# A change to a kernel

A Trainium2 kernel in raw Bass. Each change is traced through the code before it is run; then its result is given, and at the end why.

## The inputs

From the reference program:

~~~python
D_MODEL = 1024
BATCH = 1
SEQ = 256
DEPTH = 2
GRID_W = 64
CTX_LEN = 256
QBLK = 128
EPS = 1e-6
NEG_INF = -1e30
ROPE_DIM = 64
ROPE_BASE = 10000.0
N_MOD = 9
FFN_DIM = 2816
FFN_RES = 0.5
N_BRANCH = 3
DIFF_D = 64
DIFF_HEADS = D_MODEL // (2 * DIFF_D)
DIFF_V = 2 * DIFF_D
WIN_HEAD_DIM = 64
WIN_Q_HEADS = D_MODEL // WIN_HEAD_DIM
WIN_KV_HEADS = WIN_Q_HEADS // 4
WIN_GROUP = WIN_Q_HEADS // WIN_KV_HEADS
WINDOW = 128
WIN_SCALE = WIN_HEAD_DIM ** -0.5
MLA_HEADS = D_MODEL // 128
MLA_Q_RANK = 384
MLA_KV_RANK = 256
MLA_NOPE = 128
MLA_ROPE = ROPE_DIM
MLA_V = 128
MLA_SCALE = (MLA_NOPE + MLA_ROPE) ** -0.5
MIX_SPLITS = (
    DIFF_HEADS * 2 * DIFF_D,
    DIFF_HEADS * 2 * DIFF_D,
    DIFF_HEADS * DIFF_V,
    WIN_Q_HEADS * WIN_HEAD_DIM,
    WIN_KV_HEADS * WIN_HEAD_DIM,
    WIN_KV_HEADS * WIN_HEAD_DIM,
    MLA_Q_RANK,
    MLA_KV_RANK,
    MLA_ROPE,
    N_BRANCH * D_MODEL,
)
MIX_IN = sum(MIX_SPLITS)
_drawn_inputs = setup_inputs
def setup_inputs(seed: int = 0) -> dict:
    key = jax.random.key(seed)
    ks = jax.random.split(key, 19)
    nrm = lambda k, shape, scale: scale * jax.random.normal(k, shape, jnp.float32)
    return {
        'x': nrm(ks[0], (BATCH, SEQ, D_MODEL), 1.0),
        'c': nrm(ks[1], (BATCH, D_MODEL), 1.0),
        'ctx': nrm(ks[2], (BATCH, CTX_LEN, D_MODEL), 1.0),
        'c_ctx': nrm(ks[3], (D_MODEL,), 1.0),
        'ada_w': nrm(ks[4], (DEPTH, D_MODEL, N_MOD * D_MODEL), 0.3 * D_MODEL ** -0.5),
        'ada_b': nrm(ks[5], (DEPTH, N_MOD * D_MODEL), 0.02),
        'norm_g': 1.0 + nrm(ks[6], (DEPTH, 6, D_MODEL), 0.02),
        'ffn_w_in': nrm(ks[7], (DEPTH, 2, D_MODEL, 2 * FFN_DIM), D_MODEL ** -0.5),
        'ffn_w_out': nrm(ks[8], (DEPTH, 2, FFN_DIM, D_MODEL), FFN_DIM ** -0.5),
        'mix_w_in': nrm(ks[9], (DEPTH, D_MODEL, MIX_IN), D_MODEL ** -0.5),
        'diff_lambda': nrm(ks[10], (DEPTH, 4, DIFF_D), 0.1),
        'diff_subln_g': 1.0 + nrm(ks[11], (DEPTH, DIFF_V), 0.02),
        'win_sink': nrm(ks[12], (DEPTH, WIN_Q_HEADS), 0.5),
        'mla_q_norm_g': 1.0 + nrm(ks[13], (DEPTH, MLA_Q_RANK), 0.02),
        'mla_kv_norm_g': 1.0 + nrm(ks[14], (DEPTH, MLA_KV_RANK), 0.02),
        'mla_w_uq': nrm(ks[15], (DEPTH, MLA_Q_RANK, MLA_HEADS * (MLA_NOPE + MLA_ROPE)), MLA_Q_RANK ** -0.5),
        'mla_w_ukv': nrm(ks[16], (DEPTH, MLA_KV_RANK, MLA_HEADS * (MLA_NOPE + MLA_V)), MLA_KV_RANK ** -0.5),
        'branch_w': nrm(ks[17], (DEPTH, N_BRANCH, D_MODEL, D_MODEL), D_MODEL ** -0.5),
        'mix_w_out': nrm(ks[18], (DEPTH, D_MODEL, D_MODEL), D_MODEL ** -0.5),
    }
def setup_inputs(seed=0):
    import zlib
    import numpy as np
    out = dict(_drawn_inputs(seed))
    spreads = {}
    factors = {'norm_g': 5.389,
     'diff_lambda': 5.383,
     'diff_subln_g': 8.0,
     'win_sink': 8.0,
     'mla_q_norm_g': 8.0,
     'mla_kv_norm_g': 8.0}
    for name, (base, spread) in spreads.items():
        noise = np.random.default_rng([zlib.crc32(name.encode()), seed]).standard_normal(out[name].shape)
        drawn = base * np.exp(spread * noise) if base else spread * noise
        out[name] = jnp.asarray(drawn.astype(out[name].dtype))
    for name, factor in factors.items():
        out[name] = (out[name] * factor).astype(out[name].dtype)
    return out
~~~

## The kernel

This version passes the check below. Parts that the changes do not touch are left out, as marked.

~~~python
import itertools
from contextlib import ExitStack
import numpy as np
import concourse.bass as bass
from concourse import mybir
F32 = mybir.dt.float32
F32R = mybir.dt.float32r
ALU = mybir.AluOpType
ACT = mybir.ActivationFunctionType
AX_X = mybir.AxisListType.X
PAGE = 2048
P = 128
D = 1024
KC = D // P
S = 256
T = 512
# ... lines 17 to 20 left out
GRID_W = 64
# ... lines 22 to 32 left out
RAW = 4
SPLIT = 2
BANKS = 2
SCORE, TURN, OUT = 2, 6, 7
TOKEN_BANKS = {("v_b", 0): [2, 3], ("v_a", 0): [4, 5, 2, 3], ("v_b", 1): [4, 5], ("v_a", 1): [2, 3, 4, 5],
               ("uv", 0): [2, 3, 4, 5, 6, 7, 4, 5]}
STAT = 6
# ... lines 40 to 45 stand in the diff
ADA_PAIR = 2
PAIRS = KC // ADA_PAIR
PAIR = ADA_PAIR * P
GROUPED = 32
# ... lines 50 to 52 left out
class Idx:
    def __init__(self, c, step, i):
        self.c, self.step, self.i = c, step, i
    def plus(self, k):
        return Idx(self.c + k, self.step, self.i)
    def val(self, extra=0):
        if isinstance(self.i, int):
            return self.c + self.i * self.step + extra
        return self.i * self.step + (self.c + extra)
    def ring(self, size):
        if isinstance(self.i, int):
            return (self.c + self.i * self.step) % size
        assert self.step % size == 0
        return self.c % size
    def lap(self, size, extra=0):
        if isinstance(self.i, int):
# ... lines 69 to 74 stand in the diff
    eng.wait_ge(sem, value)
class Fixed:
    def __init__(self, bank_, laps):
        self.bank_, self.laps = bank_, laps
    def ring(self, size):
        return self.bank_
    def lap(self, size, extra=0):
        return self.laps + extra
class Phase:
# ... lines 84 to 90 stand in the diff
        self.per_tile, self.dst, self.cols, self.x, self.kpg = per_tile, dst, cols, x, kpg
        self.mode, self.blocks, self.nq, self.r, self.inside = mode, blocks, nq, r, inside
# ... lines 93 to 98 stand in the diff
def share(ph, ticks):
    parts = [3] + [1] * (2 * ph.steps)
    whole, so_far, out = sum(parts), 0, []
    for part in parts:
# ... lines 103 to 118 left out
def make_plan():
    plan = []
    def add(kind, layer, **kw):
        plan.append(Phase(kind, layer=layer, **kw))
        return plan[-1]
# ... lines 124 to 130 left out
    def row_norm(layer, post, pre):
# ... lines 132 to 135 left out
        else:
# ... lines 137 to 145 stand in the diff
        (0, 2): [(0, 8), (1, 0), (1, 1), (1, 2)],
# ... lines 147 to 149 left out
    for layer in range(LAYERS):
        last = layer == LAYERS - 1
        nq = S if last else T
        def ffn(sub, tokens, post, pre, head=None):
            made = vectors[(layer, sub)]
# ... lines 155 to 161 stand in the diff
                first = HEAD
            add("ffn_in", layer, sub=sub, tokens=tokens, first=first, iters=(2 * FC - first) // 4, groups=4, tiles=4,
                vectors=made,
                adds={"ghi": FC - first // 2, "glo": FC - first // 2, "made": sum(m % 3 > 0 for _, m in made)})
# ... lines 166 to 169 left out
            kw = dict(src="ffn_out", sub=sub, tokens=tokens, groups=12, tiles=4, per_tile=3)
# ... lines 171 to 174 left out
        for half in range(2):
            products = (
# ... lines 177 to 218 left out
        kw = dict(src="wo", sub=1, tokens=nq, iters=2, groups=4, tiles=4, adds={"sq": KC, "acc": KC})
        if last:
            add("rows", layer, src="wo_rows", sub=1, x="m", kpg=2, iters=2, groups=KC // 2, adds={"rsq": 4})
            row_norm(layer, (layer, 1), (layer, 2))
            ffn(2, nq, (layer, 2), None)
        else:
# ... lines 225 to 234 stand in the diff
            for tile, b in enumerate(ph.banks):
                ph.bank_used.append(token_tiles.get(b, 0))
                token_tiles[b] = at.get("vk", 0) + tile + 1
        pairs += ph.groups * ph.iters if ph.tiles == 2 * ph.groups else 0
# ... lines 239 to 260 left out
    for ph in plan:
        if ph.inside:
            ph.ticks = share(ph, sum(ticks_of(g) for g in ph.inside))
    insiders = {id(g) for ph in plan for g in (*ph.inside, *ph.products)}
    for ph in plan:
        ph.overlapped = id(ph) in insiders
    products = [ph for ph in plan if ph.iters]
# ... lines 268 to 276 stand in the diff
            return ctx.enter_context(nc.sbuf_tensor(name, shape, dt))
# ... lines 278 to 282 left out
        raw = sb("raw", [P, RAW, GROUP])
        whi = sb("whi", [P, SPLIT, GROUP], F32R)
        wlo = sb("wlo", [P, SPLIT, GROUP], F32R)
# ... lines 286 to 316 left out
        def at(name, shape, offset, dt=F32):
            assert offset + int(np.prod(shape[1:])) * 4 <= arena_bytes, name
            return nc.alloc_sbuf_tensor_at(name, shape, dt, offset=arena_at + offset)
        KB = 1024
# ... lines 321 to 325 left out
        glo = at("glo", [P, FC, T], FC * T * 4, F32R)
# ... lines 327 to 332 stand in the diff
        yahi = at("yahi", [P, 8, T], 16 * KB, F32R)
# ... lines 334 to 353 left out
        mlo = at("mlo", [P, KC, T], 72 * KB, F32R)
# ... lines 355 to 369 left out
        ps = ctx.enter_context(nc.psum_tensor("ps", [P, 8, 512], F32))
        def sem(name):
            return ctx.enter_context(nc.semaphore(name))
        raw_loaded = [sem(f"raw_loaded{s}") for s in range(RAW)]
# ... lines 374 to 384 left out
        c_row_loaded = sem("c_row_loaded")
# ... lines 386 to 391 stand in the diff
        ident_loaded = sem("ident_loaded")
# ... lines 393 to 397 left out
        done = {name: sem(f"{name}_done") for name in (
            "ghi", "glo", "gated", "xsq", "xsum", "sq", "acc", "stat", "inv", "x", "scaled", "xhi",
            "xlo", "rope", "m", "mhi", "mlo", "vk", "lsq", "lstat", "lln", "linv", "lvar", "lt", "lhi", "llo",
            "score", "bias", "exp", "prob", "turned", "pt", "pv", "yraw", "ysq", "yln", "yinv", "yfactor",
            "rsq", "rsum", "rln", "rinv", "xnew", "xnsq", "xs", "xt", "xma", "xmd", "xout", "xturn", "xtok",
            "yscaled", "yturned", "yback", "yhi", "ylo", "ybhi", "yblo", "ln", "refined", "made")}
# ... lines 404 to 416 left out
        block = ctx.enter_context(nc.Block())
# ... lines 418 to 424 stand in the diff
            for i in range(first):
                body(i)
            if ph.iters - first - last > 1:
                with eng.Fori(first, ph.iters - last) as i:
# ... lines 429 to 434 left out
        def base(ph, name):
            return ph.at.get(name, 0)
# ... lines 437 to 444 left out
        def source(ph, i, j):
# ... lines 446 to 454 left out
            if ph.src == "ffn_out":
                tile, part = divmod(j, 3)
                n = GROUP if part < 2 else (FC - 16) * P
                return pick(w[ph.sub // 2], i * 4 + (ph.first + tile))[:, part * GROUP:part * GROUP + n], n
# ... lines 459 to 464 stand in the diff
            elif ph.src == "ffn_out":
# ... lines 466 to 483 left out
        def chunk(t, c, tokens):
            if isinstance(c.i, int):
                return t[:, c.val(), 0:tokens]
            return t[:, bass.ds(c.val(), 1), 0:tokens].rearrange("p o n -> p (o n)")
# ... lines 488 to 494 stand in the diff
            t = {"q": qk_a[:, 0:8, :], "k": qk_a[:, 8:16, :], "qk": qk_a, "q_b": q_b, "k_b": k_b, "qr": qr}[ph.dst]
            if isinstance(i, int):
# ... lines 497 to 508 left out
        products = work[:, 4:8, :].rearrange("p (s c) n -> p s (c n)", s=2)
# ... lines 510 to 520 left out
        def x_rows(b, first=0, last=KC):
# ... lines 522 to 528 left out
        def scale_or_gate(eng, l, m):
            sub, part = divmod(m, 3)
# ... lines 531 to 556 left out
        def of_c(t, ph, b):
            pair, half = divmod(b, ph.nq // S)
# ... lines 559 to 569 left out
        def act_attention(act, ph):
            units, nq, many, l = ph.units, ph.nq, turns(ph), ph.layer
# ... lines 572 to 641 left out
        def dve_attention(dve, ph, step):
# ... lines 643 to 674 left out
            def squares(b):
                dve.wait_ge(done["yraw"], base(ph, "yraw") + b + 1)
                for t in range(rows):
                    part = yraw[:, b % 2, t * P:(t + 1) * P]
# ... lines 679 to 718 left out
        def pe_attention(pe, ph):
            units, many = ph.units, turns(ph)
# ... lines 721 to 729 left out
            def scores(u):
# ... lines 731 to 739 left out
                for n in range(2):
                    o = ps[:, SCORE + 2 * e + n, 0:nk]
                    half = slice(64 * n, 64 * n + 64)
# ... lines 743 to 748 left out
                if ph.mode == "b" and kc == 0:
                    other = (1 - qt) * P
# ... lines 751 to 809 left out
        def pool_attention(pool, ph):
            nq = ph.nq
            yield
            for s in range(ph.steps):
                for b in ended(ph, s - 4):
                    pool.wait_ge(done["yfactor"], base(ph, "yfactor") + b + 1)
                    rows = nq // P
                    part = yraw[:, b % 2, 0:nq].rearrange("p (t c) -> p t c", t=rows)
                    factors = yfac[:, b % 2, 0:rows].unsqueeze(2).to_broadcast([P, rows, P])
                    pool.tensor_tensor(part, part, factors, ALU.mult).then_inc(done["yscaled"], 1)
                yield
                for b in ended(ph, s - 6):
                    pool.wait_ge(done["yhi"], base(ph, "yhi") + b + 1)
                    pool.tensor_tensor(yalo[:, b, 0:nq], ya[:, b, 0:nq], yahi[:, b, 0:nq].bitcast(F32),
                                       ALU.subtract).then_inc(done["ylo"], 1)
                yield
        @block.sync
        def _(sp):
            sp.dma_start(cvec[:, :, :], io["cvec"]).then_inc(c_loaded, 16)
            sp.dma_start(c_row[0:1, :], io["c_rows"]).then_inc(c_row_loaded, 16)
            sp.dma_start(ident[:, :], io["ident"]).then_inc(ident_loaded, 16)
            for b in range(BATCHES):
                some = slice(b * KC // BATCHES, (b + 1) * KC // BATCHES)
                sp.dma_start(x[:, some, :], io["x"][:, some, :]).then_inc(x_loaded[b], 16)
            for j in range(OPENED):
                sp.dma_start(raw[:, j, :], io["ffn_in"][0][0][j]).then_inc(raw_loaded[j], 16)
            sp.dma_start(ada_b[:, :, :, :, :], io["ada_b"]).then_inc(biases_loaded, 16)
            sp.dma_start(norm_g[:, :, :, :, :], io["norm_g"]).then_inc(biases_loaded, 16)
# ... lines 838 to 841 left out
            sp.wait_ge(silu_rows_made, 2)
            sp.dma_start(silu_rows, c_row[0:1, :]).then_inc(silu_rows_stored, 16)
            def group_loads(ph, i):
# ... lines 845 to 859 stand in the diff
                some = slice(h * T, (h + 1) * T)
                sp.wait_ge(done["xout"], n + 1)
                sp.dma_start(out[b * P:(b + 1) * P, some], y_rows[:, b, some]).then_inc(stored, 16)
            sp.wait_ge(stored, 16 * 4)
        @block.gpsimd
        def _(pool):
            def add_square(n, number, cols):
                pool.wait_ge(done["sq"], n.val(1))
                wait(pool, done["acc"], n.val())
# ... lines 869 to 876 stand in the diff
            def gate_as_rows(ph):
                n = ph.src == "out_rows"
                column = mods[:, ph.layer, 3 * ph.sub + 2, :, 0]
# ... lines 880 to 888 left out
            def load_ada(block):
                index = block.val()
# ... lines 891 to 911 left out
            def cosine(ph, i, j):
# ... lines 913 to 915 left out
                wait(pool, done["rope"], r.val(-1))
# ... lines 917 to 931 left out
            for dst, name in small:
                pool.dma_start(dst[tuple([slice(None)] * len(dst.shape))], io[name]).then_inc(consts_loaded, 16)
# ... lines 934 to 938 left out
            for ph in plan:
                if ph.kind == "ffn_in" and ph.vectors:
                    feed_modulation_vectors(ph)
                if ph.kind == "norm":
# ... lines 943 to 948 stand in the diff
                    gate_as_rows(ph)
                if ph.src == "wo" and ph.fresh:
                    pool.wait_ge(done["m"], base(ph, "m"))
                    pool.dma_start(x[:, :, 0:ph.tokens], x_kept[:, :, 0:ph.tokens]).then_inc(x_back, 16)
                if ph.kind == "y" and not ph.overlapped:
                    if ph.fresh:
                        wait(pool, done["stat"], base(ph, "stat"))
                        wait(pool, done["rope"], base(ph, "rope"))
# ... lines 957 to 983 left out
        def _(act):
            steps = 0
            table = [None]
            def use_table(name):
                if table[0] != name:
# ... lines 989 to 999 stand in the diff
                act.wait_ge(done[name], stat)
# ... lines 1001 to 1005 left out
            def high(ph, c):
# ... lines 1007 to 1009 left out
            def before_tiles(ph):
                for b in range(BANKS):
                    act.wait_ge(bank_free[b], tiles_before(ph, b))
                if ph.kind == "rope":
                    wait(act, done["m"], base(ph, "m"))
            def act_tile(ph, i, j):
# ... lines 1016 to 1020 left out
                free = bank_free[n.ring(BANKS)]
                if ph.tiles == 2 * ph.groups and j % 2 == 0:
                    act.wait_ge(first_done, Idx(ph.half + j // 2, ph.groups, i).val(1))
# ... lines 1024 to 1068 left out
            def latents_high(ph):
                for tile in range(HEAD):
                    yield
                    c = {2: 0, 3: 1, 4: 2, 5: 3, 6: 4}.get(tile)
                    if c is not None:
                        tk = ph.tokens if c < QC else T
                        act.wait_ge(done["lt"], base(ph, "lt") + c + 1)
                        act.activation(lhi[:, c, 0:tk], lat[:, c, 0:tk], ACT.Copy).then_inc(done["lhi"], 1)
# ... lines 1077 to 1088 left out
            def output_tile(ph, i, j):
                n, c = bank(ph, i, j), ph.first + i * ph.tiles + j
                act.wait_ge(group_used, last_group(ph, i, j).val(1))
                wait(act, done["acc"], Idx(base(ph, "sq") + j, ph.tiles, i).val(-1))
                act.activation(tmp[:, j % 2, ph.span], ps[:, n.ring(BANKS), ph.span], ACT.Square)\
                   .then_inc(done["sq"], 1)
                for s in streams(ph.span):
                    last = act.activation(work[:, c, sl(s)], ps[:, n.ring(BANKS), sl(s)], ACT.Identity,
                                          scale=mods[:, ph.layer, 3 * ph.sub + 2, c, s:s + 1])
                last.then_inc(bank_free[n.ring(BANKS)], 1)
            def output_tiles(ph):
# ... lines 1100 to 1106 stand in the diff
                output_tile(ph, i, j)
                yield
            def token_tiles(ph, i):
                dst = {"v_a": v_a, "v_b": v_b, "uv": v_c}[ph.src]
                act.wait_ge(group_used, last_group(ph, i, 0).val(1))
                for t in token_blocks(ph):
                    act.activation(dst[:, t, i * ph.cols:(i + 1) * ph.cols],
                                   ps[:, token_bank(ph, i, t), 0:ph.cols], ACT.Copy).then_inc(done["vk"], 1)
            def row_squares(ph, h):
                act.wait_ge(group_used, last_group(ph, h, 0).val(1))
# ... lines 1117 to 1123 left out
            def rows_modulated(ph, pair):
                l, sub = ph.pre
# ... lines 1126 to 1130 left out
            def rows_high(ph, pair):
# ... lines 1132 to 1134 left out
                act.activation(xhi[:, some, 0:S], modulated[:, some, :], ACT.Copy).then_inc(done["xhi"], 2)
# ... lines 1136 to 1151 left out
            def act_products(ph):
                if ph.kind == "y":
                    yield from output_tiles(ph)
# ... lines 1155 to 1161 stand in the diff
                if ph.kind == "v":
# ... lines 1163 to 1166 left out
            def normed_high(ph, c):
                l, sub = ph.pre
# ... lines 1169 to 1220 left out
            for ph in plan:
# ... lines 1222 to 1228 left out
                elif ph.kind == "ffn_in":
# ... lines 1230 to 1236 stand in the diff
                            a, b = bank(ph, i, 2 * j), bank(ph, i, 2 * j + 1)
                            act.wait_ge(group_used, last_group(ph, i, 2 * j).val(1))
                            act.activation(tmp[:, 0, 0:tk], ps[:, a.ring(BANKS), 0:tk], ACT.Silu)\
                               .then_inc(bank_free[a.ring(BANKS)], 1)
                            act.wait_ge(bank_free[b.ring(BANKS)], b.lap(BANKS, 1))
# ... lines 1242 to 1248 left out
                elif ph.kind == "y":
# ... lines 1250 to 1254 left out
                    if ph.src == "ffn_out":
                        act.wait_ge(done["glo"], base(ph, "glo"))
# ... lines 1257 to 1264 stand in the diff
                        body(i)
                elif ph.kind in ("rope", "plain") and not ph.overlapped:
                    def body(i, ph=ph):
                        for j in range(ph.tiles):
                            for half in act_tile(ph, i, j):
                                pass
                    before_tiles(ph)
                    run(act, ph, body)
# ... lines 1273 to 1279 stand in the diff
                    if ph.x == "g":
# ... lines 1281 to 1287 stand in the diff
                elif ph.kind == "rownorm":
# ... lines 1289 to 1295 left out
                elif ph.kind == "gate" and not ph.overlapped:
                    act.wait_ge(done["yraw"], base(ph, "yraw"))
                    act.wait_ge(group_used, ph.g)
                    for j in range(ph.tiles):
                        for h, half in enumerate(act_tile(ph, 0, j)):
                            for c in (4 * j + 2 * h, 4 * j + 2 * h + 1):
                                act.activation(ybhi[:, c, 0:tk], yb[:, c, 0:tk], ACT.Copy).then_inc(done["ybhi"], 1)
# ... lines 1303 to 1311 left out
        @block.vector
# ... lines 1313 to 1323 stand in the diff
                steps += 1
                dve.wait_ge(dve_step, steps)
            def low(ph, c):
                tk = ph.tokens
                dve.wait_ge(done["mhi"], base(ph, "mhi") + c + 1)
                dve.scalar_tensor_tensor(mlo[:, c, 0:tk], merged[:, c, 0:tk], 0.5, mhi[:, c, 0:tk].bitcast(F32),
                                         ALU.mult, ALU.subtract).then_inc(done["mlo"], 1)
            def dve_tile(ph, i, j):
# ... lines 1332 to 1339 left out
                free = bank_free[n.ring(BANKS)]
                if ph.kind == "rope":
# ... lines 1342 to 1344 left out
                    dve.wait_ge(free, n.lap(BANKS, 1))
                    step(dve.stream_shuffle(b, a, [(m + 16) % 32 for m in range(32)]))
                    step(dve.tensor_tensor(b, b, sin[:, :], ALU.mult))
                    dve.wait_ge(rope_mul, r.val(1))
# ... lines 1349 to 1371 left out
            def latents_scaled(ph):
# ... lines 1373 to 1381 left out
                def low(c):
# ... lines 1383 to 1483 left out
            def residual_ready(ph):
                l, sub = ph.post
# ... lines 1486 to 1488 left out
            def scaled(ph, c):
                l, sub = ph.pre
# ... lines 1491 to 1495 left out
            def normed_low(ph, c):
                l, sub = ph.pre
# ... lines 1498 to 1503 left out
            def residual_added(ph, b):
                many = [P, KC // BATCHES, S]
                dve.tensor_tensor(batch(work, ph, b), batch(work, ph, b),
                                  inv[:, ph.span].unsqueeze(1).to_broadcast(many), ALU.mult).then_inc(done["gated"], 1)
# ... lines 1508 to 1510 left out
            def squares_summed(ph, b):
                dve.wait_ge(done["xsq"], base(ph, "xsq") + b + 1)
# ... lines 1513 to 1521 stand in the diff
                residual_ready(ph)
# ... lines 1523 to 1562 left out
            def rows_modulated(ph, pair):
                l, sub = ph.pre
# ... lines 1565 to 1622 left out
            def finish_vectors(ph):
# ... lines 1624 to 1626 left out
                span = slice(2 * (FIRST_ADA * KC + first), 2 * (FIRST_ADA * KC + last))
# ... lines 1628 to 1634 left out
            for ph in plan:
# ... lines 1636 to 1641 left out
                    dve_opening(ph)
# ... lines 1643 to 1649 stand in the diff
                                split_lo(g.plus(1))
                            split_lo(g.plus(2))
                            dve.wait_ge(bank_free[a.ring(BANKS)], a.lap(BANKS, 1))
                            dve.wait_ge(group_used, last_group(ph, i, 2 * j + 1).val(1))
                            dve.tensor_tensor(tmp[:, 1, 0:tk], tmp[:, 0, 0:tk], ps[:, b.ring(BANKS), 0:tk],
                                              ALU.mult).then_inc(bank_free[b.ring(BANKS)], 1)
                            for n in range(count // 2):
                                ada_block(Idx(first + j * count // 2 + n, count, i))
                            dve.wait_ge(done["ghi"], p.val(1))
                            c = Idx(ph.first // 2 + j, 2, i)
                            dve.tensor_tensor(chunk(glo, c, tk), tmp[:, 1, 0:tk], chunk(ghi, c, tk).bitcast(F32),
                                              ALU.subtract).then_inc(done["glo"], 1)
# ... lines 1662 to 1682 left out
                    finish_vectors(ph)
# ... lines 1684 to 1690 stand in the diff
                        for l in range(LAYERS):
                            step(dve.scalar_tensor_tensor(lam[:, l:l + 1], elam[:, l, 1:2], lambda_init[l],
                                                          elam[:, l, 0:1], ALU.subtract, ALU.subtract))
# ... lines 1694 to 1704 left out
                        finish_vectors(ph)
# ... lines 1706 to 1716 stand in the diff
                                    step(row_gated(ph, 0, b))
# ... lines 1718 to 1722 left out
                elif ph.kind == "gate" and not ph.overlapped:
                    for j in range(ph.tiles):
                        for h, half in enumerate(dve_tile(ph, 0, j)):
                            for c in (4 * j + 2 * h, 4 * j + 2 * h + 1):
                                dve.wait_ge(done["ybhi"], base(ph, "ybhi") + c + 1)
                                dve.tensor_tensor(yblo[:, c, 0:tk], yb[:, c, 0:tk], ybhi[:, c, 0:tk].bitcast(F32),
                                                  ALU.subtract).then_inc(done["yblo"], 1)
# ... lines 1730 to 1740 left out
        def _(pe):
            def mod_rows_made(n):
# ... lines 1743 to 1745 left out
                many = P // GROUPED
# ... lines 1747 to 1791 left out
            def group_pieces(ph, j):
                if ph.src == "ffn_out":
                    tile, part = divmod(j, 3)
# ... lines 1795 to 1800 left out
            def moving(ph, tile):
# ... lines 1802 to 1809 left out
                if ph.src == "uk":
# ... lines 1811 to 1818 stand in the diff
                    n = bank(ph, i, tile)
                    if start:
                        wait(pe, bank_free[n.ring(BANKS)], n.lap(BANKS))
# ... lines 1822 to 1826 left out
                            pe.wait_ge(done[ready], base(ph, ready) - chunks + first + c + 1)
# ... lines 1828 to 1842 stand in the diff
                last.then_inc(group_used, 1)
                yield
            def lat_sums(ph):
                parts = [(0, QC, ph.tokens), (QC, KVC, T)]
                for t, (first, count, tk) in enumerate(parts):
                    n = bank(ph, 0, t)
                    wait(pe, bank_free[n.ring(BANKS)], n.lap(BANKS))
# ... lines 1850 to 1855 left out
            def pe_tiles(region):
                for ph in region.inside:
                    if ph.kind == "latnorm":
                        yield from lat_sums(ph)
                    else:
                        for i in range(ph.iters):
# ... lines 1862 to 1868 stand in the diff
                pe.wait_ge(hi_ready, g.val(1))
# ... lines 1870 to 1876 stand in the diff
                        o = ps[:, token_bank(ph, i, t), 0:ph.cols]
                        for c in range(ph.kpg):
# ... lines 1879 to 1886 left out
                            else:
                                pe.matmul(o, hi[:, kc, tokens], whi[:, s, cols], start=j == 0 and c == 0,
                                          stop=False)
                                pe.matmul(o, lo[:, kc, tokens], whi[:, s, cols], start=False, stop=False)
# ... lines 1891 to 1903 stand in the diff
                        for c in range(ph.kpg):
                            kc = j * ph.kpg + c
                            if i == 0 and b == 0 and not low:
# ... lines 1907 to 1914 left out
                last.then_inc(group_used, 1)
# ... lines 1916 to 1923 left out
            def x_turned(ph, k):
                wait(pe, done["xtok"], k - 1)
# ... lines 1926 to 1935 left out
            def pe_norm(ph):
                def total(parts):
# ... lines 1938 to 2013 left out
def layout(x, c, ctx, c_ctx, ada_w, ada_b, norm_g, ffn_w_in, ffn_w_out, mix_w_in, diff_lambda, diff_subln_g,
# ... lines 2015 to 2020 left out
    pairs = ada_w[0][:, :2 * D].reshape(KC, P, 2, PAIRS, PAIR).transpose(2, 3, 1, 0, 4).reshape(2, PAIRS, P, KC * PAIR)
# ... lines 2022 to 2060 left out
    row, col = (token // GRID_W).astype(np.float32), (token % GRID_W).astype(np.float32)
# ... lines 2062 to 2085 left out
~~~

## The check

Each version is built for the chip and then run in the instruction-level simulator with its race detector on. The run must end, and the outputs must be finite and agree with the reference within bounds. A version can fail by a data race, a semaphore race, a deadlock, NaN or inf, wrong values, a read of memory that it has not written, or a refusal by the build. The simulator fills memory that was never written with NaN and refuses most reads of bytes that still belong to an earlier tile.

## Change 1, to the kernel above

~~~diff
--- before.py
+++ after.py
@@ -40,6 +40,10 @@
 ROWS_BANKS, MODS_BANKS = [2, 3], [4, 5]
 HALF_STAT = 7
 HEAD = 8
+KEPT = 7
+KEPT_HI, KEPT_LO = {0: 0, 2: 1, 3: 2, 6: 3}, {4: 2}
+HEAD_HI, HEAD_LO = {0: 4, 2: 5, 3: 6, 4: 7, 7: 8}, {1: 4, 4: 6, 7: 8}
+POOL_LO = [0, 1, 3, 5, 7]
 BATCHES = 2
 GROUP = 1024
 FIRST_ADA = 2
@@ -69,6 +73,37 @@
             return (self.c + self.i * self.step) // size + extra
         assert self.step % size == 0
         return self.i * (self.step // size) + (self.c // size + extra)
+class Weights:
+    def __init__(self, plan):
+        self.kept = next(ph for ph in plan if ph.kept)
+        self.first, self.many = self.kept.w, self.kept.groups * self.kept.iters
+        self.head = self.first + self.many
+        self.pool = [self.head + t for t in POOL_LO]
+        users, before = {}, {}
+        for ph in plan:
+            for n in range(ph.groups * ph.iters):
+                users.setdefault(ph.w + n, []).append(ph.g + n)
+        self.total = len(users)
+        self.free = []
+        for w in range(self.total):
+            place = self.place(w)
+            other = before.get(place)
+            self.free.append(users[self.first][0] if other is None and place[0] == "kept" else
+                             0 if other is None else users[other][-1] + 1)
+            before[place] = w
+    def place(self, w):
+        tile, ring = w - self.first, self.first % SPLIT
+        if 0 < tile < self.many:
+            return "kept", tile - 1
+        if self.many <= tile < self.many + 2:
+            return "ring", (ring + tile - self.many + 1) % SPLIT
+        if self.many + 2 <= tile < 2 * self.many:
+            return "kept", tile - self.many - 2
+        return "ring", w % SPLIT
+    def free_at(self, g):
+        return self.free[g.val()] if isinstance(g.i, int) else g.val(self.free[g.c] - g.c)
+    def by_pool(self, w):
+        return sum(p < w for p in self.pool)
 def wait(eng, sem, value):
     if isinstance(value, int) and value <= 0:
         return
@@ -84,7 +119,7 @@
     def __init__(self, kind, layer, src=None, tokens=None, first=0, iters=0, groups=0, tiles=0, adds=None,
                  sub=None, post=None, pre=None, vectors=(), per_tile=1, dst=None, cols=0, x=None,
                  kpg=0, mode=None, blocks=0, nq=0, r=0, inside=(), scale=1.0, side=(), after=None, span=None,
-                 head=False, fresh=False, products=(), half=False):
+                 head=False, fresh=False, products=(), half=False, keeps=False, kept=False, early=False):
         self.kind, self.layer, self.src, self.tokens, self.first = kind, layer, src, tokens, first
         self.iters, self.groups, self.tiles, self.adds = iters, groups, tiles, dict(adds or {})
         self.sub, self.post, self.pre, self.vectors = sub, post, pre, vectors
@@ -93,6 +128,7 @@
         self.scale, self.side, self.after = scale, side, after
         self.span = slice(*(span or (0, tokens)))
         self.head, self.fresh, self.products, self.halved = head, fresh, products, half
+        self.keeps, self.kept, self.early = keeps, kept, early
         self.peel_first = self.peel_last = False
 def ticks_of(ph):
     return ph.tiles if ph.kind == "latnorm" else 2 * ph.groups * ph.iters
@@ -137,9 +173,10 @@
             adds["xout"] = 4
         add("rownorm", layer, post=post, pre=pre, tokens=S, adds=adds)
     def last_products(layer, post, pre, **kw):
-        add("y", layer, span=(0, S), fresh=not kw.get("first", 0), **kw)
+        keep = kw["src"] == "wo"
+        add("y", layer, span=(0, S), fresh=not kw.get("first", 0), keeps=keep, **kw)
         first_half = half_norm(layer, post, pre, 0)
-        first_half.products = (add("y", layer, span=(S, T), **kw),)
+        first_half.products = (add("y", layer, span=(S, T), kept=keep, **kw),)
     opening(0, (0, 0))
     vectors = {
         (0, 0): [(0, 2), (0, 3), (0, 4), (0, 5), (0, 6)],
@@ -155,7 +192,7 @@
             first = 0
             if head:
                 products = add("head", layer, src="ffn_in", sub=sub, tokens=S, iters=1, groups=HEAD, tiles=HEAD,
-                               head=True)
+                               head=True, early=sub == 2)
                 half_norm(layer, *head, 1).products = (products,)
                 add("ffn_in", layer, sub=sub, tokens=T, span=(S, T), iters=HEAD // 4, groups=4, tiles=4, head=True,
                     adds={"ghi": HEAD // 2, "glo": HEAD // 2})
@@ -225,10 +262,17 @@
             last_products(layer, (layer, 1), (layer, 2), **kw)
             ffn(2, nq, (layer, 2), (layer + 1, 0), ((layer, 1), (layer, 2)))
     at = {}
-    g = n = pairs = heads = 0
+    g = w = n = pairs = heads = 0
+    kept_from = None
     token_tiles = {}
     for ph in plan:
-        ph.g, ph.n, ph.half, ph.at, ph.heads = g, n, pairs, dict(at), heads
+        ph.g, ph.w, ph.n, ph.half, ph.at, ph.heads = g, w, n, pairs, dict(at), heads
+        if ph.keeps:
+            kept_from = w
+        if ph.kept:
+            ph.w = kept_from
+        else:
+            w += ph.groups * ph.iters
         if ph.kind == "v":
             ph.banks = TOKEN_BANKS[(ph.src, ph.first)]
             ph.bank_used = []
@@ -268,9 +312,9 @@
     products[0].peel_first = True
     next(ph for ph in products if ph.kind == "rope").peel_first = True
     products[-1].peel_last = True
-    return plan, g
+    return plan, Weights(plan)
 def build(nc, io, silu_rows, gate_rows, x_kept, out):
-    plan, all_groups = make_plan()
+    plan, weights = make_plan()
     lambda_init = [0.8 - 0.6 * float(np.exp(-0.3 * l)) for l in range(LAYERS)]
     with ExitStack() as ctx:
         def sb(name, shape, dt=F32):
@@ -327,6 +371,7 @@
         ada = at("ada", [P, ADA_RING, D], 88 * KB)
         squares = at("squares", [P, KC, S], 88 * KB)
         work = at("work", [P, KC, T], 96 * KB)
+        kept = at("kept", [P, KEPT, 2, GROUP], 0, F32R)
         qk_a = at("qk_a", [P, 16, T], 0)
         ya = at("ya", [P, 8, T], 0)
         yalo = at("yalo", [P, 8, T], 0, F32R)
@@ -386,6 +431,7 @@
         c_spread = sem("c_spread")
         hi_ready = sem("hi_ready")
         lo_ready = sem("lo_ready")
+        pool_lo_ready = sem("pool_lo_ready")
         group_used = sem("group_used")
         bank_free = [sem(f"bank_free{b}") for b in range(HEAD)]
         c_zeroed = sem("c_zeroed")
@@ -418,7 +464,7 @@
         def run(eng, ph, body):
             first = 1 if ph.peel_first else 0
             last = 1 if ph.peel_last else 0
-            if ph.iters == 1 or ph.groups % RAW:
+            if ph.iters == 1 or ph.groups % RAW or ph.keeps:
                 for i in range(ph.iters):
                     body(i)
                 return
@@ -459,6 +505,20 @@
             first = {("uq", "rope"): 4}.get((ph.src, ph.kind), 0 if ph.kind == "v" else ph.first)
             n = w.shape[-1]
             return pick(w, i * ph.groups + (first + j)), n
+        def split_place(g):
+            if isinstance(g.i, int):
+                kind, p = weights.place(g.val())
+                if kind == "kept":
+                    return kept[:, p, 0, :], kept[:, p, 1, :]
+                return whi[:, p, :], wlo[:, p, :]
+            return whi[:, g.ring(SPLIT), :], wlo[:, g.ring(SPLIT), :]
+        def wait_low(eng, g):
+            if isinstance(g.i, int) and g.val() in weights.pool:
+                eng.wait_ge(pool_lo_ready, weights.pool.index(g.val()) + 1)
+            else:
+                wait(eng, lo_ready, g.val(1 - weights.by_pool(g.val() if isinstance(g.i, int) else g.c)))
+        def head_tile(t):
+            return Idx(weights.head + t, 0, 0)
         def last_group(ph, i, j):
             if ph.kind in ("v", "rows"):
                 own = ph.groups - 1
@@ -488,7 +548,7 @@
         def split_ahead(split, ph, i, j):
             per_group = ph.tiles // ph.groups
             if j % per_group == 0:
-                split(Idx(ph.g + j // per_group + 1, ph.groups, i))
+                split(Idx(ph.w + j // per_group + 1, ph.groups, i))
         def rope_dst(ph, i, j, cols):
             if ph.dst == "kr":
                 return kr[:, cols]
@@ -845,15 +905,15 @@
                 for j in range(ph.groups):
                     if opened(ph, i, j):
                         continue
-                    g = Idx(ph.g + j, ph.groups, i)
-                    wait(sp, lo_ready, g.val(1 - RAW))
+                    g = Idx(ph.w + j, ph.groups, i)
+                    wait_low(sp, g.plus(-RAW))
                     src, n = source(ph, i, j)
                     sp.dma_start(raw[:, g.ring(RAW), 0:n], src).then_inc(raw_loaded[g.ring(RAW)], 16)
             for ph in plan:
                 if ph.iters and ph.head:
                     for i in range(ph.iters):
                         group_loads(ph, i)
-                elif ph.iters:
+                elif ph.iters and not ph.kept:
                     run(sp, ph, lambda i, ph=ph: group_loads(ph, i))
             for n in range(4):
                 b, h = divmod(n, 2)
@@ -869,8 +929,20 @@
                 pool.tensor_tensor(acc[:, cols], acc[:, cols], tmp[:, number, cols], ALU.add)\
                     .then_inc(done["acc"], 1)
             def squares_added(ph):
+                many = GROUP // 4
                 for tile in range(ph.iters * ph.tiles):
                     add_square(Idx(base(ph, "sq") + tile, 0, 0), tile % 2, ph.span)
+                    if ph.kept:
+                        piece = slice(tile % 4 * many, (tile % 4 + 1) * many)
+                        last = pool_low(POOL_LO[tile // 4], piece)
+                        if tile % 4 == 3:
+                            last.then_inc(pool_lo_ready, 1)
+            def pool_low(t, piece):
+                g = head_tile(t)
+                hi, lo = split_place(g)
+                pool.wait_ge(hi_ready, g.val(1))
+                return pool.tensor_tensor(lo[:, piece], raw[:, g.ring(RAW), piece], hi[:, piece].bitcast(F32),
+                                          ALU.subtract)
             def spill(ph):
                 pool.wait_ge(done["x"], residual(ph, KC - 1))
                 pool.dma_start(x_kept[:, :, :], x[:, :, :]).then_inc(x_stored, 16)
@@ -943,6 +1015,9 @@
                     for part in ph.products:
                         if part.kind == "y":
                             squares_added(part)
+                        if part.early:
+                            for t in POOL_LO[2:]:
+                                pool_low(t, slice(0, GROUP)).then_inc(pool_lo_ready, 1)
                     if ph.pre[1] == 1 and ph.span.stop == T and ph.layer < LAYERS - 1:
                         spill(ph)
                 if ph.kind == "rows":
@@ -989,11 +1064,11 @@
                     act.preload_act_table_set(name)
                     table[0] = name
             def split_hi(g):
-                if isinstance(g.i, int) and g.val() >= all_groups:
+                if isinstance(g.i, int) and g.val() >= weights.total:
                     return
                 act.wait_ge(raw_loaded[g.ring(RAW)], g.lap(RAW, 1) * 16)
-                wait(act, group_used, g.val(1 - SPLIT))
-                act.activation(whi[:, g.ring(SPLIT), :], raw[:, g.ring(RAW), :], ACT.Copy).then_inc(hi_ready, 1)
+                wait(act, group_used, weights.free_at(g))
+                act.activation(split_place(g)[0], raw[:, g.ring(RAW), :], ACT.Copy).then_inc(hi_ready, 1)
             def inverse(bank, cols, width, stat, name="stat"):
                 nonlocal steps
                 dst = inv[:, cols]
@@ -1100,7 +1175,10 @@
                 for tile in range(ph.iters * ph.tiles):
                     i, j = divmod(tile, ph.tiles)
                     for group in range(ph.per_tile):
-                        split_hi(Idx(ph.g + ph.per_tile * tile + group + 1, 0, 0))
+                        if not ph.kept:
+                            split_hi(Idx(ph.w + ph.per_tile * tile + group + 1, 0, 0))
+                        elif tile in KEPT_HI:
+                            split_hi(head_tile(KEPT_HI[tile]))
                         if group == 0 and tile:
                             output_tile(ph, *divmod(tile - 1, ph.tiles))
                         yield
@@ -1155,7 +1233,10 @@
                     return
                 for i in range(ph.iters):
                     for j in range(ph.groups):
-                        split_hi(Idx(ph.g + j + 1, ph.groups, i))
+                        if not ph.early:
+                            split_hi(Idx(ph.w + j + 1, ph.groups, i))
+                        elif j in HEAD_HI:
+                            split_hi(head_tile(HEAD_HI[j]))
                         if ph.kind == "v" and i and not j:
                             token_tiles(ph, i - 1)
                         yield
@@ -1230,7 +1311,7 @@
                     use_table(SILU)
                     def body(i, ph=ph, tk=tk):
                         for j in range(2):
-                            g = Idx(ph.g + 2 * j, ph.groups, i)
+                            g = Idx(ph.w + 2 * j, ph.groups, i)
                             if not opened(ph, i, 2 * j + 1):
                                 split_hi(g.plus(1))
                             split_hi(g.plus(2))
@@ -1257,8 +1338,10 @@
                         act.wait_ge(done["made"], base(ph, "made"))
                     def body(i, ph=ph, tk=tk):
                         for j in range(ph.tiles):
-                            g = Idx(ph.g + ph.per_tile * j, ph.groups, i)
+                            g = Idx(ph.w + ph.per_tile * j, ph.groups, i)
                             for t in range(ph.per_tile):
+                                if ph.keeps and i * ph.tiles + j + 1 == KEPT - 2:
+                                    act.wait_ge(done["mlo"], base(ph, "mlo"))
                                 split_hi(g.plus(1 + t))
                             output_tile(ph, i, j)
                     for i in range(ph.iters):
@@ -1273,7 +1356,7 @@
                 elif ph.kind == "v":
                     for i in range(ph.iters):
                         for j in range(ph.groups):
-                            split_hi(Idx(ph.g + j + 1, ph.groups, i))
+                            split_hi(Idx(ph.w + j + 1, ph.groups, i))
                         token_tiles(ph, i)
                 elif ph.kind == "rows":
                     use_table(LN_EXP)
@@ -1281,7 +1364,7 @@
                         act.wait_ge(done["glo"], base(ph, "glo"))
                     for i in range(ph.iters):
                         for j in range(ph.groups):
-                            split_hi(Idx(ph.g + j + 1, ph.groups, i))
+                            split_hi(Idx(ph.w + j + 1, ph.groups, i))
                             if i and not j:
                                 row_squares(ph, 0)
                     row_squares(ph, 1)
@@ -1313,11 +1396,11 @@
         def _(dve):
             steps = 0
             def split_lo(g):
-                if isinstance(g.i, int) and g.val() >= all_groups:
+                if isinstance(g.i, int) and g.val() >= weights.total:
                     return
                 dve.wait_ge(hi_ready, g.val(1))
-                dve.tensor_tensor(wlo[:, g.ring(SPLIT), :], raw[:, g.ring(RAW), :],
-                                  whi[:, g.ring(SPLIT), :].bitcast(F32), ALU.subtract).then_inc(lo_ready, 1)
+                hi, lo = split_place(g)
+                dve.tensor_tensor(lo, raw[:, g.ring(RAW), :], hi.bitcast(F32), ALU.subtract).then_inc(lo_ready, 1)
             def step(ins):
                 nonlocal steps
                 ins.then_inc(dve_step, 1)
@@ -1513,9 +1596,14 @@
                 first, second = squares[:, 4 * b:4 * b + 2, :], squares[:, 4 * b + 2:4 * b + 4, :]
                 dve.tensor_tensor(first, first, second, ALU.add).then_inc(done["xsum"], 1)
             def dve_products(ph):
+                early = KEPT_LO if ph.kept else HEAD_LO if ph.early else None
                 for i in range(ph.iters):
                     for j in range(ph.groups):
-                        split_lo(Idx(ph.g + j + 1, ph.groups, i))
+                        n = i * ph.groups + j
+                        if early is None:
+                            split_lo(Idx(ph.w + j + 1, ph.groups, i))
+                        elif n in early:
+                            split_lo(head_tile(early[n]))
                         yield
             def dve_norm(ph):
                 newton(step, dve, base(ph, "inv") + 1, HALF_STAT, ph.span, D)
@@ -1643,7 +1731,7 @@
                 elif ph.kind == "ffn_in":
                     def body(i, count, first, ph=ph, tk=tk):
                         for j in range(2):
-                            g = Idx(ph.g + 2 * j, ph.groups, i)
+                            g = Idx(ph.w + 2 * j, ph.groups, i)
                             a, b = bank(ph, i, 2 * j), bank(ph, i, 2 * j + 1)
                             p = Idx(base(ph, "ghi") + j, 2, i)
                             if not opened(ph, i, 2 * j + 1):
@@ -1684,7 +1772,7 @@
                 elif ph.kind == "y":
                     def body(i, ph=ph):
                         for j in range(ph.groups):
-                            split_lo(Idx(ph.g + j + 1, ph.groups, i))
+                            split_lo(Idx(ph.w + j + 1, ph.groups, i))
                     run(dve, ph, body)
                     if ph is lambda_beside:
                         dve.wait_ge(lam_exp, 1)
@@ -1706,11 +1794,11 @@
                 elif ph.kind == "v":
                     for i in range(ph.iters):
                         for j in range(ph.groups):
-                            split_lo(Idx(ph.g + j + 1, ph.groups, i))
+                            split_lo(Idx(ph.w + j + 1, ph.groups, i))
                 elif ph.kind == "rows":
                     for i in range(ph.iters):
                         for j in range(ph.groups):
-                            split_lo(Idx(ph.g + j + 1, ph.groups, i))
+                            split_lo(Idx(ph.w + j + 1, ph.groups, i))
                             if i and j == 1:
                                 dve.wait_ge(gate_loaded, 32 if ph.x == "g" else 16)
                                 for b in range(2):
@@ -1811,8 +1899,8 @@
                     return lhi, llo, QC, "llo", QC + KVC
                 return xhi, xlo, 0, "xlo", KC
             def group_products(ph, i, j):
-                g = Idx(ph.g + j, ph.groups, i)
-                s = g.ring(SPLIT)
+                g = Idx(ph.w + j, ph.groups, i)
+                high, low = split_place(g)
                 pieces = group_pieces(ph, j)
                 for tile, c, col, start, stop in pieces:
                     hi, lo, first, ready, chunks = moving(ph, tile)
@@ -1828,15 +1916,15 @@
                     if (tile, c) == pieces[0][:2]:
                         pe.wait_ge(hi_ready, g.val(1))
                     o = ps[:, n.ring(BANKS), ph.span]
-                    w = whi[:, s, col:col + P]
+                    w = high[:, col:col + P]
                     pe.matmul(o, w, hi[:, first + c, ph.span], start=start, stop=False)
                     pe.matmul(o, w, lo[:, first + c, ph.span], start=False, stop=False)
                 yield
-                pe.wait_ge(lo_ready, g.val(1))
+                wait_low(pe, g)
                 for tile, c, col, start, stop in pieces:
                     hi, lo, first, _, _ = moving(ph, tile)
                     n = bank(ph, i, tile)
-                    last = pe.matmul(ps[:, n.ring(BANKS), ph.span], wlo[:, s, col:col + P], hi[:, first + c, ph.span],
+                    last = pe.matmul(ps[:, n.ring(BANKS), ph.span], low[:, col:col + P], hi[:, first + c, ph.span],
                                      start=False, stop=stop)
                     if stop and len({piece[0] for piece in pieces}) == 2 and tile == pieces[0][0]:
                         last.then_inc(first_done, 1)
@@ -1862,7 +1950,7 @@
                             for j in range(ph.groups):
                                 yield from group_products(ph, i, j)
             def token_products(ph, i, j):
-                g = Idx(ph.g + j, ph.groups, i)
+                g = Idx(ph.w + j, ph.groups, i)
                 s = g.ring(SPLIT)
                 hi, lo, first = (lhi, llo, QC) if ph.x == "lat" else (xhi, xlo, 0)
                 blocks = token_blocks(ph)
@@ -1870,7 +1958,7 @@
                 for low in range(2):
                     if low:
                         yield
-                        pe.wait_ge(lo_ready, g.val(1))
+                        wait_low(pe, g)
                     for t in blocks:
                         if j == 0 and not low:
                             wait(pe, done["vk"], ph.bank_used[token_tile(ph, i, t)])
@@ -1891,13 +1979,13 @@
                 last.then_inc(group_used, 1)
                 yield
             def row_products(ph, i, j):
-                g = Idx(ph.g + j, ph.groups, i)
+                g = Idx(ph.w + j, ph.groups, i)
                 s = g.ring(SPLIT)
                 hi, lo, ready, chunks = (mhi, mlo, "mlo", KC) if ph.x == "m" else (ghi, glo, "glo", FC)
                 pe.wait_ge(hi_ready, g.val(1))
                 for low in range(2):
                     if low:
-                        pe.wait_ge(lo_ready, g.val(1))
+                        wait_low(pe, g)
                     for b in range(2):
                         o = ps[:, row_bank(i, b), :]
                         tokens = slice(b * P, (b + 1) * P)
~~~

### Trace

1. The hunks, in order.
- New constants: `KEPT`, the maps `KEPT_HI/KEPT_LO/HEAD_HI/HEAD_LO`, and `POOL_LO`.
- `Weights`: numbers weights (w) apart from uses (g), and places each in a ring slot or in `kept`.
- `Phase` flags `keeps`, `kept`, `early`; `last_products` and `ffn` set them; the plan loop gives a kept phase the w of its keeping phase.
- Arena tensor `kept`, 7 x 2 x 1024 x 4 = 56 KiB at offset 0, and semaphore `pool_lo_ready`.
- `run` unrolls a keeping phase; `split_place`, `wait_low`, `head_tile` are new.
- Sync queue: loads by w, skips the kept phase, waits by `wait_low`.
- Pool: some low parts through `pool_low`.
- ACT and DVE: splits by w, with the maps in kept and early phases.
- PE: weights through `split_place` in `group_products`, low waits through `wait_low`.

2. Numbers. `wo` has `iters=2, groups=4`, so `many` is 8. Let F be `weights.first`, H = F + 8 = `weights.head`, r = F % 2. `place` gives: F to ring slot r; F+1..F+7 to kept 0..6; H (tile 8) to ring r+1; H+1 to ring r; H+2..H+7 to kept 0..5; H+8 (tile 16) to ring by parity. Kept 0..6 fill bytes 0 to 57344, inside an arena that already holds `work` at 96 KiB. No new space is taken there.

3. Does `kept` overwrite live data? It overlaps `ya`, `yalo`, `yahi`, and part of `glo`, which starts at 45056. For the first write in a kept place, `free` is `users[self.first][0]`, so ACT waits until every use before the keeping phase has ended, which covers PE reads of the y tensors. From F+5 (kept 4, byte 32768) ACT also waits `done["mlo"]`, by `i * ph.tiles + j + 1 == KEPT - 2`. The offset of `merged` is in a left-out line. The printed waits look aimed at it; nothing printed contradicts them.

4. Are the Pool operands legal? `pool_low` reads `raw` and the high part and writes the low part, all SBUF, which the Trainium skill permits to GpSimd (only PSUM is closed to it). The four pieces of 256 columns cover 1024. The increment stands on piece 3; each Q7 core works on its own partitions in order, so that completion covers the earlier pieces. This closes.

5. What does the protocol expect of high splits? Phases split one ahead: `split_ahead` uses `ph.w + j // per_group + 1`, so F is split by the phase before. The kept and early maps then name H..H+3 (`KEPT_HI` values 0 to 3) and H+4..H+8 (`HEAD_HI` values 4 to 8). Each of H..H+8 is thus named once there.

6. What does the keeping phase itself split? On ACT the body runs `split_hi(g.plus(1 + t))` with `g = Idx(ph.w + ph.per_tile * j, ph.groups, i)` and `per_tile` 1. First trip i=0, j=0: F+1. Middle trip i=1, j=0: F+5. Last trip i=1, j=3: F+8 = H. The only early return is `g.val() >= weights.total`, and H is far below that. So H is split here, into `whi` slot r+1, and `hi_ready` becomes H+1. The body and its loop are printed whole; no guard stands in them.

7. Does the kept phase split H again? In `output_tiles`, tile 0 is in `KEPT_HI` with value 0: `split_hi(head_tile(0))`. It waits `raw_loaded` for H, already met, and `group_used` at `free[H]`, which is one past the use of F-1, long passed. The same slot is written a second time, and `hi_ready` becomes H+2 with only H split.

8. DVE repeats the pattern. Its y body runs `split_lo(Idx(ph.w + j + 1, ph.groups, i))`; the last trip is H again, writing `wlo` slot r+1 and incrementing `lo_ready`. Before it, weights 0..F+7 give `lo_ready` = F+8 = H, so it becomes H+1. H is also in `weights.pool`, so Pool writes the same low slot, and `by_pool` takes H out of the DVE count. `lo_ready` is one too high.

9. Could the extra counts be absorbed? For H+2, `wait_low` asks `lo_ready >= H+3 - by_pool(H+2)` = H+3-2 = H+1. That value already stands at the end of the keeping phase, before H+2's low part exists. For DVE's `KEPT_LO {4: 2}`, `split_lo(H+2)` waits `hi_ready >= H+3`. The counts are H+2 after the second split of H, then H+3 after H+1 at kept tile 2. So that wait taken alone would be met before ACT has split H+2 at tile 3. Nothing printed in `dve_products` between these ticks ties DVE to ACT's write of kept 0 high. By this count alone, the read by DVE and the write by ACT are unordered.

10. Raw slots. The sync queue loads H+6 into the slot of H+2 after `wait_low(sp, g.plus(-RAW))`, which asks only `lo_ready >= H+1`, again already met. The load before it, H+5, waits `pool_lo_ready` 2, so Pool has done H and H+1 and ACT has passed kept tile 7. The `lo_ready` wait does not cover DVE's read of raw H+2. By that count alone, the DMA may overwrite it while it is read, or before. The DMA queue order gives no help, since the order of reads on DVE is not tied to it.

11. The slot r+1 itself. DVE in the keeping phase reads `whi` for H after `hi_ready >= H+1`; ACT's second write of that slot waits only on the raw load and an old `group_used`. ACT may meet other DVE waits in the left-out norm lines, so this pair alone is less certain. Pool's write of `wlo` slot r+1 against DVE's earlier write stands the same way.

12. Could this end as a hang or a semaphore race? Both counters run high, so no wait starves by it. `hi_ready` is incremented by ACT alone and `lo_ready` by DVE alone, each in its own queue's order, so no wait is met by different engines' increments. The values re-split are the same bytes, so wrong numbers would need an actual overlap, while the detector looks for missing order.

13. Weighing. The counts in steps 6 to 9 hold on every schedule: one surplus in `hi_ready` and one in `lo_ready`. By the counts alone, the clearest consequences are DVE reading kept 0 high without ACT's write ordered before it, and the raw slot of H+2 reloaded with its reader unordered. The forecast is a data race reported in the kept and head phases of layer 0, ahead of any comparison of values.

Verdict before the run: it fails with a data race (chance of passing: 7 in 100).

### Result

The version failed with a data race.

~~~text
RaceCondition: Single-core race (core 0)
WRITE(whi) without proper synchronization with prior op READ(whi) which is DVE instruction #1160, but this WRITE is only synchronized with DVE instructions through #1159.
Prior Instruction I-8613 : DVE TensorTensor wait:S[hi_ready]>=201 out=[dt.float32r@wlo_set+1024:[[2048, 128], [1, 1024]]] in=[dt.float32@raw_set:[[4096, 128], [1, 1024]], dt.float32@whi_set+1024:[[2048, 128], [1, 1024]]] op=AluOpType.subtract  update:S[lo_ready]++1
Current Instruction I-4225 : ACT Activation wait:S[group_used]>=192 out=[dt.float32r@whi_set+1024:[[2048, 128], [1, 1024]]] in=[dt.float32@raw_set:[[4096, 128], [1, 1024]], 0, 1, 0] func=ActivationFunctionType.Copy  update:S[hi_ready]++1
~~~

## Trying a fix

Steps 6 to 8 and 11 found this: `hi_ready` 201 and `group_used` 192 give H = 200, F = 192; I-8613 is DVE's extra low split, I-4225 ACT's second high split. The keeping phase must stop at F+7 on both engines, because Pool owns H's low part.

~~~diff
--- before.py
+++ after.py
@@ -1343,5 +1343,6 @@
                                 if ph.keeps and i * ph.tiles + j + 1 == KEPT - 2:
                                     act.wait_ge(done["mlo"], base(ph, "mlo"))
-                                split_hi(g.plus(1 + t))
+                                if not ph.keeps or i * ph.tiles + j + 1 < weights.many:
+                                    split_hi(g.plus(1 + t))
                             output_tile(ph, i, j)
                     for i in range(ph.iters):
@@ -1773,5 +1774,6 @@
                     def body(i, ph=ph):
                         for j in range(ph.groups):
-                            split_lo(Idx(ph.w + j + 1, ph.groups, i))
+                            if not ph.keeps or i * ph.groups + j + 1 < weights.many:
+                                split_lo(Idx(ph.w + j + 1, ph.groups, i))
                     run(dve, ph, body)
                     if ph is lambda_beside:
~~~

H is then split once by ACT at kept tile 0 and once by Pool. `hi_ready` and `lo_ready` both stand at H when the keeping phase ends; DVE's H+2 raises `lo_ready` to H+1, exactly what `wait_low` asks. H+8 likewise needs H+4 and gets it. The remaining risk is a hidden second fault: reuse of the `kept` bytes by later arena tensors, or a symbolic `free_at` just after the head, both partly in left-out lines. Chance of passing: 71 in 100.

The patched version passed the check.

The run confirms that with one high split by ACT and one low split by Pool the race is gone; the patched version was not run on a chip. It cures the fault and adds no wait. ACT now splits H only at kept tile 0, still ahead of its first use in the head phase. The cause's "must stop at F+7 on both engines" is too strong: Pool's ownership settles only DVE, and dropping `0: 0` from `KEPT_HI` would remove ACT's duplicate. Neither hunk was tested alone.

## Why change 1 failed

A rewrite of a slot must be ordered after the slot's readers; the code and the message give this rule. In the starting kernel `ph.g` numbered each use afresh, so each was split once.

The reported rewrite carries equal bytes, but its surplus `hi_ready` increment lets PE or DVE start one weight early. The Trainium skill's architecture page says engines synchronize only through semaphores, so a chip could read stale weights (not run).

The trace in hindsight. Steps 6 and 7 decided it, and step 11 held the reported pair. The message settles step 11's doubt: no wait in the left-out norm lines orders the two. Step 13 put the kept 0 pair and the raw reload first; the message names neither. With each weight split once in the patched version, the counts are exact again. Step 3 rested on the unprinted offset of `merged`; the passing run reported no fault there.

To carry over. When a phase that splits one weight ahead is followed by a hand-written split schedule, list every weight the phase boundary splits on ACT, DVE and Pool and check that its high part and its low part are each made exactly once, or that a repeat is ordered after the slot's readers and allowed for in the counts; an unplanned duplicate both rewrites a slot and leaves the counting semaphore one high.
